# A change to a kernel

A Trainium2 kernel in Tile for eight cores. Each change is traced through the code before it is run; then its result is given, and at the end why.

## The inputs

From the reference program:

~~~python
D_MODEL = 1024
BATCH = 1
SEQ = 1024
DEPTH = 1
PLE_DIM = 256
EPS = 1e-6
RG_WIDTH = 512
RG_BLOCKS = 8
RG_BLOCK_DIM = RG_WIDTH // RG_BLOCKS
RG_CONV = 4
RG_C = 8.0
FOX_HEADS = 8
FOX_HEAD_DIM = 64
FOX_WIDTH = FOX_HEADS * FOX_HEAD_DIM
FOX_QBLOCK = 128
FOX_F_BIAS = 3.0
ML_HEADS = 4
ML_HEAD_DIM = 128
ML_WIDTH = ML_HEADS * ML_HEAD_DIM
ML_CHUNK = 128
ML_F_BIAS = 3.0
MIX_WIDTH = RG_WIDTH + FOX_WIDTH + ML_WIDTH
IN_SIZES = (RG_WIDTH, RG_WIDTH,
            FOX_WIDTH, FOX_WIDTH, FOX_WIDTH, FOX_HEADS, FOX_WIDTH,
            ML_WIDTH, ML_WIDTH, ML_WIDTH, ML_HEADS, ML_HEADS, ML_WIDTH, ML_WIDTH)
IN_WIDTH = sum(IN_SIZES)
kernel_name = "hybrid_rglru_fox_mlstm_parallel_heads"
_drawn_inputs = setup_float32
def setup_float32(seed: int = 0) -> dict:
    key = jax.random.key(0)
    ks = jax.random.split(key, 20)
    def nrm(k, shape, scale):
        return scale * jax.random.normal(k, shape, jnp.float32)
    u = jax.random.uniform(ks[10], (DEPTH, RG_WIDTH), jnp.float32, minval=0.9, maxval=0.999)
    a0 = u ** (1.0 / RG_C)
    rg_lambda = jnp.log(a0) - jnp.log1p(-a0)
    return {
        "x": nrm(ks[0], (BATCH, SEQ, D_MODEL), 1.0),
        "p": nrm(ks[1], (DEPTH, BATCH, SEQ, PLE_DIM), 1.0),
        "norm_g": 1.0 + nrm(ks[2], (DEPTH, D_MODEL), 0.02),
        "w_in": nrm(ks[3], (DEPTH, D_MODEL, IN_WIDTH), D_MODEL ** -0.5),
        "rg_conv_w": nrm(ks[4], (DEPTH, RG_CONV, RG_WIDTH), RG_CONV ** -0.5),
        "rg_conv_b": nrm(ks[5], (DEPTH, RG_WIDTH), 0.01),
        "rg_wa": nrm(ks[6], (DEPTH, RG_BLOCKS, RG_BLOCK_DIM, RG_BLOCK_DIM), RG_BLOCK_DIM ** -0.5),
        "rg_ba": nrm(ks[7], (DEPTH, RG_WIDTH), 0.01),
        "rg_wx": nrm(ks[8], (DEPTH, RG_BLOCKS, RG_BLOCK_DIM, RG_BLOCK_DIM), RG_BLOCK_DIM ** -0.5),
        "rg_bx": nrm(ks[9], (DEPTH, RG_WIDTH), 0.01),
        "rg_lambda": rg_lambda,
        "fox_b_f": FOX_F_BIAS + nrm(ks[11], (DEPTH, FOX_HEADS), 0.5),
        "fox_q_g": 1.0 + nrm(ks[12], (DEPTH, FOX_HEAD_DIM), 0.02),
        "fox_k_g": 1.0 + nrm(ks[13], (DEPTH, FOX_HEAD_DIM), 0.02),
        "ml_b_i": nrm(ks[14], (DEPTH, ML_HEADS), 0.5),
        "ml_b_f": ML_F_BIAS + nrm(ks[15], (DEPTH, ML_HEADS), 0.5),
        "w_out": nrm(ks[16], (DEPTH, MIX_WIDTH, D_MODEL), (MIX_WIDTH ** -0.5) * ((2 * DEPTH) ** -0.5)),
        "ple_norm_g": 1.0 + nrm(ks[17], (DEPTH, D_MODEL), 0.02),
        "w_ple_gate": nrm(ks[18], (DEPTH, D_MODEL, D_MODEL), D_MODEL ** -0.5),
        "w_ple": nrm(ks[19], (DEPTH, PLE_DIM, D_MODEL), 0.5 * PLE_DIM ** -0.5),
    }
def setup_float32(seed=0):
    import zlib
    import numpy as np
    out = dict(_drawn_inputs(seed))
    spreads = {}
    factors = {'rg_conv_b': 4.632,
     'rg_ba': 64.0,
     'rg_bx': 64.0,
     'fox_b_f': 25.064,
     'fox_q_g': 8.0,
     'fox_k_g': 8.0,
     'ml_b_f': 21.477,
     'ple_norm_g': 64.0}
    for name, (base, spread) in spreads.items():
        noise = np.random.default_rng([zlib.crc32(name.encode()), seed]).standard_normal(out[name].shape)
        drawn = base * np.exp(spread * noise) if base else spread * noise
        out[name] = __import__('jax').numpy.asarray(drawn.astype(out[name].dtype))
    for name, factor in factors.items():
        out[name] = (out[name] * factor).astype(out[name].dtype)
    return out
def setup_inputs():
    return {k: jnp.asarray(v).astype(jnp.bfloat16) for k, v in setup_float32(0).items()}
~~~

## The kernel

This version passes the check below.

~~~python
from concourse import mybir
import concourse.bass as bass
ALL = ("core_a", "core_b", "hbm")
F32 = mybir.dt.float32
BF = mybir.dt.bfloat16
ACT = mybir.ActivationFunctionType
ALU = mybir.AluOpType
AX = mybir.AxisListType
def input_shard_spec():
    return {
        "rg_conv_w": (None, None, ALL),
        "rg_conv_b": (None, ALL),
        "rg_wa": (None, ALL, None, None),
        "rg_ba": (None, ALL),
        "rg_wx": (None, ALL, None, None),
        "rg_bx": (None, ALL),
        "rg_lambda": (None, ALL),
        "fox_b_f": (None, ALL),
        "ml_b_i": (None, ("core_a", "core_b")),
        "ml_b_f": (None, ("core_a", "core_b")),
        "p": (None, None, ALL, None),
    }
EPS = 1e-6
GROUPS = [list(range(8))]
CN, CG, CGL, CRG, CQK, CMQ, CMK, NW = 0, 320, 323, 328, 456, 584, 712, 840
def kernel(tc, ins, outs):
    nc = tc.nc
    V, S, P, T = nc.vector, nc.scalar, nc.gpsimd, nc.tensor
    x, w_in, w_out = ins["x"], ins["w_in"], ins["w_out"]
    pid = nc.partition_id()
    with (
        tc.sbuf_pool(name="const", bufs=1) as cp,
        tc.sbuf_pool(name="work", bufs=1) as wp,
        tc.sbuf_pool(name="xs", bufs=2) as xp,
        tc.sbuf_pool(name="xf", bufs=2) as xf,
        tc.sbuf_pool(name="small", bufs=4) as sp,
        tc.psum_pool(name="ps", bufs=6) as pp,
        tc.psum_pool(name="po", bufs=2) as po,
        tc.manual_schedule(),
    ):
        def ps(dtype=F32, shape=(128, 512)):
            return pp.tile(list(shape), dtype, name="ps", tag="ps")
        def wt(shape, dtype, name, tag=None):
            return wp.tile(list(shape), dtype, name=name, tag=tag) if tag else wp.tile(list(shape), dtype, name=name)
        ident = cp.tile([128, 128], BF, name="ident")
        V.memset(ident[:], 0.0)
        P.affine_select(out=ident[:], in_=ident[:], compare_op=ALU.not_equal, fill=1.0, base=0, pattern=[[-1, 128]], channel_multiplier=1)
        nhalf = cp.tile([128, 16], F32, name="nhalf")
        V.memset(nhalf[:], -0.5)
        euler = cp.tile([128, 1], F32, name="euler")
        V.memset(euler[:], 2.718281828459045)
        warm = cp.tile([128, 1], F32, name="warm")
        S.activation(warm[:], euler[:], ACT.Ln)
        xt = []
        for i in range(2):
            t = xf.tile([128, 4, 1024], BF, name="xf", tag="xf")
            xt += [t[:, 0:2], t[:, 2:4]]
        w = wt([128, 8, NW], BF, "w")
        def wload(eng, c0, n, src):
            eng.dma_start(
                out=w[:, :, c0 : c0 + n],
                in_=w_in[0, :, src].rearrange("(k p) c -> p k c", p=128),
                allow_slow_non_contiguous=True,
            )
        def xload(i):
            nc.sync.dma_start(
                out=xt[i],
                in_=x[0, 256 * i : 256 * i + 256, :].rearrange("(a p) f -> p a f", p=128),
            )
        def col(base, width, idx):
            return bass.ds(base + idx * width, width)
        def small(eng, out, src):
            eng.dma_start(out=out, in_=src, allow_slow_non_contiguous=True)
        g_col = cp.tile([128, 8], BF, name="g_col")
        rgp = cp.tile([128, 8], BF, name="rgp")
        gb = cp.tile([128, 3], BF, name="gb")
        gqk = cp.tile([128, 1], BF, name="gqk")
        wab = cp.tile([128, 2, 128], BF, name="wab")
        V.memset(wab[:], 0.0)
        small(nc.sync, rgp[0:64, 7:8], ins["rg_lambda"][0].unsqueeze(1))
        xload(0)
        small(nc.sync, g_col[:], ins["norm_g"][0].rearrange("(k p) -> p k", p=128))
        xload(1)
        wload(nc.sync, CQK, 64, col(1024, 64, pid))
        wload(nc.sync, CQK + 64, 64, col(1536, 64, pid))
        xload(2)
        xload(3)
        wload(nc.sync, CRG, 64, col(0, 64, pid))
        wload(nc.sync, CRG + 64, 64, col(512, 64, pid))
        small(nc.sync, rgp[0:64, 0:4], ins["rg_conv_w"][0].rearrange("k c -> c k"))
        for j, nm in enumerate(("rg_conv_b", "rg_ba", "rg_bx")):
            small(nc.sync, rgp[0:64, 4 + j : 5 + j], ins[nm][0].unsqueeze(1))
        wload(nc.sync, CN, 64, col(2048, 64, pid))
        wload(nc.sync, CN + 64, 64, col(4104, 64, pid))
        wload(nc.sync, CN + 128, 64, col(2568, 64, pid))
        wload(nc.sync, CN + 192, 64, col(4624, 64, pid))
        wload(nc.sync, CN + 256, 64, col(5136, 64, pid))
        wload(nc.sync, CG, 1, col(2560, 1, pid))
        wload(nc.sync, CG + 1, 1, col(4616, 1, pid // 2))
        wload(nc.sync, CG + 2, 1, col(4620, 1, pid // 2))
        wload(nc.sync, CMK, 128, col(3592, 128, pid // 2))
        wload(nc.sync, CMQ, 128, col(3080, 128, pid // 2))
        small(P, wab[0:64, 0, 0:64], ins["rg_wa"][0, 0])
        small(P, wab[0:64, 1, 0:64], ins["rg_wx"][0, 0])
        small(P, gqk[0:64], ins["fox_q_g"][0].unsqueeze(1))
        small(P, gqk[64:128], ins["fox_k_g"][0].unsqueeze(1))
        wom = wt([128, 4, 1024], BF, "wom")
        nc.sync.dma_start(out=wom[:], in_=w_out[0, 0:512].rearrange("(r p) n -> p r n", p=128))
        wo = wt([128, 8, 1024], BF, "wo")
        nc.sync.dma_start(out=wo[0:64], in_=w_out[0, 512:1024].rearrange("(r p) n -> p r n", p=64))
        nc.sync.dma_start(out=wo[64:128], in_=w_out[0, 1024:1536].rearrange("(r p) n -> p r n", p=64))
        wpl = wt([128, 2, 1024], BF, "wpl")
        nc.sync.dma_start(out=wpl[:], in_=ins["w_ple"][0].rearrange("(k p) n -> p k n", p=128))
        pt = wt([128, 256], BF, "pt")
        nc.sync.dma_start(out=pt[:], in_=ins["p"][0, 0])
        xo = wt([128, 1024], BF, "xo")
        nc.sync.dma_start(out=xo[:], in_=x[0, bass.ds(pid * 128, 128), :])
        g2 = wt([128, 1024], BF, "g2")
        nc.sync.dma_start(out=g2[:], in_=ins["ple_norm_g"][0:1, :].broadcast_to([128, 1024]))
        identf = cp.tile([128, 128], F32, name="identf")
        V.memset(identf[:], 0.0)
        P.affine_select(out=identf[:], in_=identf[:], compare_op=ALU.not_equal, fill=1.0, base=0, pattern=[[-1, 128]], channel_multiplier=1)
        tri = cp.tile([128, 128], F32, name="tri")
        V.memset(tri[:], 1.0)
        P.affine_select(out=tri[:], in_=tri[:], compare_op=ALU.is_ge, fill=0.0, base=0, pattern=[[1, 128]], channel_multiplier=-1)
        ones = cp.tile([128, 128], F32, name="ones")
        V.memset(ones[:], 1.0)
        blkc = cp.tile([128, 2], BF, name="blkc")
        V.memset(blkc[:], 0.0)
        V.memset(blkc[0:64, 0:1], 1.0 / 64)
        V.memset(blkc[64:128, 1:2], 1.0 / 64)
        lnq = cp.tile([128, 1], F32, name="lnq")
        V.memset(lnq[:], -1.3862943611198906)
        tiny = cp.tile([128, 1], F32, name="tiny")
        V.memset(tiny[:], 2.0**-62)
        zrow = cp.tile([128, 512], BF, name="zrow")
        V.memset(zrow[:], 0.0)
        for j, nm in enumerate(("fox_b_f", "ml_b_i", "ml_b_f")):
            small(P, gb[:, j : j + 1], ins[nm][0:1, 0:1].broadcast_to([128, 1]))
        v2 = wt([128, 8, 2, 65], BF, "v2")
        V.memset(v2[:, :, :, 64:65], 1.0)
        Q = wt([128, 1024], BF, "Q")
        K = wt([128, 1024], BF, "K")
        csp = wt([128, 8, 128], BF, "csp", "cspyn")
        NM = wt([128, 8, 128], BF, "NM")
        mq = cp.tile([128, 128], BF, name="mq")
        mk = cp.tile([128, 128], BF, name="mk")
        mbig = cp.tile([128, 128], F32, name="mbig")
        V.memset(mq[:], 0.0)
        V.memset(mk[:], 0.0)
        V.memset(mbig[:], 0.0)
        gcf = cp.tile([128, 8], F32, name="gcf")
        def wscale(c0, n):
            for k in range(8):
                V.tensor_scalar(w[:, k, c0 : c0 + n], w[:, k, c0 : c0 + n], gcf[:, k : k + 1], None, ALU.mult)
        wl = wt([128, 8, 256], BF, "wl")
        def wsplit(c0, n):
            gbc = gcf[:].unsqueeze(2).broadcast_to([128, 8, n])
            tmp = wt([128, 8, 128], F32, "wtmp", "wtmp")
            P.tensor_tensor(tmp[:], w[:, :, c0 : c0 + n], gbc, ALU.mult)
            P.tensor_copy(w[:, :, c0 : c0 + n], tmp[:])
            P.tensor_tensor(wl[:, :, c0 - CMQ : c0 - CMQ + n], tmp[:], w[:, :, c0 : c0 + n], ALU.subtract)
        uT = wt([128, 8, 1024], BF, "uT", "uTg")
        ss = wt([128, 8], F32, "ss")
        ms = wt([128, 8], F32, "ms")
        rs = wt([128, 8], F32, "rs")
        rsh = wt([128, 8], F32, "rsh")
        gl6 = wt([128, 8, 6], F32, "gl6")
        G = wt([128, 8, 2, 64], BF, "G")
        junkv = wt([128, 1024], BF, "junkv", "kn")
        def xstage(i):
            xi = xt[i // 2][:, i % 2, :]
            pt_ = ps(BF, (128, 8, 128))
            for k in range(8):
                T.transpose(pt_[:, k, :], xi[:, 128 * k : 128 * k + 128], ident[:])
            V.tensor_copy(uT[:, :, 128 * i : 128 * i + 128], pt_[:])
            if i == 3:
                V.scalar_tensor_tensor(junkv[:], xi, 1.0, xi, ALU.mult, ALU.mult, accum_out=ss[:, i : i + 1])
            else:
                junk = xp.tile([128, 1024], BF, name="junk")
                S.activation(junk[:], xi, ACT.Square, accum_out=ss[:, i : i + 1])
            if i % 2:
                c = slice(i - 1, i + 1)
                P.tensor_scalar(ms[:, c], ss[:, c], 1.0 / 1024, EPS, ALU.mult, ALU.add)
                P.tensor_tensor(rs[:, c], ms[:, c], nhalf[:, 0:2], ALU.pow)
        def nat(i):
            pv = ps(F32, (128, CGL + 3))
            for k in range(8):
                T.matmul(pv[:], lhsT=uT[:, k, 128 * i : 128 * i + 128], rhs=w[:, k, 0 : CGL + 3], start=k == 0, stop=k == 7)
            th = xp.tile([128, 192], BF, name="thn")
            S.activation(th[:], pv[:, 128:320], ACT.Tanh, scale=rsh[:, i : i + 1])
            V.tensor_copy(gl6[:, i, :], pv[:, CG : CG + 6])
            V.tensor_scalar(v2[:, i, :, 0:64], pv[:, 0:128].rearrange("p (a b) -> p a b", a=2), rs[:, i : i + 1], None, ALU.mult)
            V.scalar_tensor_tensor(G[:, i, 0, :], th[:, 0:64], 1.0, pv[:, 128:192], ALU.add, ALU.mult)
            V.scalar_tensor_tensor(G[:, i, 1, :], th[:, 128:192], 1.0, pv[:, 256:320], ALU.add, ALU.mult)
            V.scalar_tensor_tensor(G[:, i, 1, :], th[:, 64:128], 1.0, G[:, i, 1, :], ALU.add, ALU.mult)
        def proj(c0, h, t=None, src=None, more=False, fresh=False):
            first = t is None or fresh
            if t is None:
                t = ps()
            s_ = w if src is None else src
            for k in range(8):
                T.matmul(t[:], lhsT=s_[:, k, c0 : c0 + 128], rhs=uT[:, k, 512 * h : 512 * h + 512], start=first and k == 0, stop=k == 7 and not more)
            return t
        rgf = cp.tile([128, 8], F32, name="rgf")
        l1 = cp.tile([128, 4], F32, name="l1")
        s4 = cp.tile([128, 2], F32, name="s4")
        xstage(0)
        xstage(1)
        V.scalar_tensor_tensor(l1[0:64, 0:1], rgp[0:64, 7:8], -1.0, rgp[0:64, 7:8], ALU.mult, ALU.min)
        V.tensor_scalar(l1[0:64, 3:4], rgp[0:64, 7:8], -1.0, 0.0, ALU.mult, ALU.max)
        P.tensor_tensor(l1[0:64, 1:2], euler[0:64], l1[0:64, 0:1], ALU.pow)
        S.activation(l1[0:64, 2:3], l1[0:64, 1:2], ACT.Ln, bias=1.0)
        P.memset(Q[64:128], 0.0)
        P.memset(K[64:128], 0.0)
        P.memset(Q[96:99], 1.0)
        P.memset(K[64:65], 1.0)
        V.tensor_copy(gcf[:], g_col[:])
        xstage(2)
        xstage(3)
        wscale(CQK, 128)
        zq = [po.tile([128, 512], F32, name="po", tag="po") for _ in range(2)]
        proj(CQK, 0, t=zq[0], fresh=True)
        for i in range(4, 8):
            xstage(i)
        P.tensor_scalar(rsh[:], rs[:], 0.5, None, ALU.mult)
        rsb = wt([128, 8], BF, "rsb")
        P.tensor_copy(rsb[:], rs[:])
        P.affine_select(out=mq[:], in_=mq[:], compare_op=ALU.is_ge, fill=-1e30, base=0, pattern=[[-1, 128]], channel_multiplier=1)
        P.affine_select(out=mk[:], in_=mk[:], compare_op=ALU.is_ge, fill=-1e30, base=0, pattern=[[1, 128]], channel_multiplier=-1)
        P.affine_select(out=mbig[:], in_=mbig[:], compare_op=ALU.is_ge, fill=1e30, base=0, pattern=[[1, 128]], channel_multiplier=-1)
        P.memset(csp[:], 0.0)
        P.memset(NM[:], 0.0)
        proj(CQK, 1, t=zq[1], fresh=True)
        wscale(CRG, 128)
        V.tensor_tensor(s4[0:64, 0:1], l1[0:64, 2:3], l1[0:64, 3:4], ALU.add)
        V.tensor_scalar(s4[0:64, 1:2], s4[0:64, 0:1], -4.0, None, ALU.mult)
        V.tensor_scalar(s4[0:64, 0:1], s4[0:64, 0:1], 4.0, None, ALU.mult)
        V.tensor_copy(s4[64:128], s4[0:64])
        sq = [xp.tile([128, 512], BF, name="sq") for _ in range(2)]
        for h in range(2):
            S.activation(sq[h][:], zq[h][:], ACT.Square)
        RX = wt([128, 1024], F32, "RX", "rxpq")
        zr = [proj(CRG, 0), None]
        for h in range(2):
            pr = ps()
            for j in range(4):
                T.matmul(pr[:, 128 * j : 128 * j + 128], lhsT=rsb[:, 4 * h + j : 4 * h + j + 1].broadcast_to([128, 128]), rhs=ident[:], start=True, stop=True)
            S.copy(RX[:, 512 * h : 512 * h + 512], pr[:])
        pqk = ps(F32, (128, 8, 2))
        for j in range(8):
            T.matmul(pqk[:, j, :], lhsT=sq[j // 4][:, 128 * (j % 4) : 128 * (j % 4) + 128], rhs=blkc[:], start=True, stop=True)
        zr[1] = proj(CRG, 1)
        qk_ms = wt([128, 8, 2], F32, "qk_ms")
        V.scalar_tensor_tensor(qk_ms[:], ms[:].unsqueeze(2).broadcast_to([128, 8, 2]), EPS, pqk[:], ALU.mult, ALU.add)
        wscale(CN, 320)
        wg3 = wt([128, 8, 3], F32, "wg3")
        V.tensor_tensor(wg3[:], w[:, :, CG : CG + 3], gcf[:].unsqueeze(2).broadcast_to([128, 8, 3]), ALU.mult)
        V.tensor_copy(w[:, :, CG : CG + 3], wg3[:])
        V.tensor_tensor(w[:, :, CGL : CGL + 3], wg3[:], w[:, :, CG : CG + 3], ALU.subtract)
        qk_rs = wt([128, 8, 2], F32, "qk_rs")
        qk_hl = wt([128, 2, 8, 2, 64], BF, "qk_hl", "qkW")
        for h in range(2):
            c = slice(4 * h, 4 * h + 4)
            P.tensor_tensor(qk_rs[:, c], qk_ms[:, c], nhalf[:, 0:8].rearrange("p (a b) -> p a b", b=2), ALU.pow)
            qk_b = qk_rs[:, c].unsqueeze(3).broadcast_to([128, 4, 2, 64])
            P.tensor_copy(qk_hl[:, 0, c], qk_b)
            P.tensor_tensor(qk_hl[:, 1, c], qk_b, qk_hl[:, 0, c], ALU.subtract)
        V.tensor_copy(rgp[64:128], rgp[0:64])
        V.tensor_copy(rgf[:], rgp[:])
        xr = wt([128, 516], BF, "xr")
        V.memset(xr[0:64, 0:3], 0.0)
        sg = wt([128, 512], BF, "sg")
        zg = wt([128, 512], BF, "zg")
        V.tensor_tensor(xr[0:64, 3:515], zr[0][0:64], RX[0:64, 0:512], ALU.mult)
        V.tensor_tensor(zg[0:64], zr[0][64:128], RX[64:128, 0:512], ALU.mult)
        V.tensor_copy(xr[64:128, 0:3], xr[0:64, 512:515])
        V.tensor_tensor(xr[64:128, 3:515], zr[1][0:64], RX[0:64, 512:1024], ALU.mult)
        V.tensor_tensor(zg[64:128], zr[1][64:128], RX[64:128, 512:1024], ALU.mult)
        V.tensor_copy(wab[64:128, :, 64:128], wab[0:64, :, 0:64])
        dg = cp.tile([128, 4, 128], BF, name="dg")
        for q in range(4):
            V.tensor_scalar(dg[:, q, :], ident[:], rgf[:, q : q + 1], None, ALU.mult)
        hb = cp.tile([128, 2], F32, name="hb")
        V.tensor_scalar(hb[:], rgf[:, 5:7], 0.5, None, ALU.mult)
        gqf = cp.tile([128, 1], F32, name="gqf")
        V.tensor_scalar(gqf[0:64], gqk[0:64], 0.125, None, ALU.mult)
        V.tensor_copy(gqf[64:128], gqk[64:128])
        th = xp.tile([128, 512], BF, name="thb")
        S.activation(th[:], zg[:], ACT.Tanh, scale=0.5)
        nat(0)
        V.scalar_tensor_tensor(sg[:], th[:], 1.0, zg[:], ALU.add, ALU.mult)
        pc = ps()
        for q in range(4):
            T.matmul(pc[:], lhsT=dg[:, q, :], rhs=xr[:, q : q + 512], start=q == 0, stop=q == 3)
        xc = wt([128, 512], BF, "xc")
        S.activation(xc[:], pc[:], ACT.Identity, bias=rgf[:, 4:5])
        nat(1)
        pr_ = ps()
        T.matmul(pr_[:], lhsT=wab[:, 0, :], rhs=xc[:], start=True, stop=True)
        pi_ = ps()
        T.matmul(pi_[:], lhsT=wab[:, 1, :], rhs=xc[:], start=True, stop=True)
        tr = wt([128, 512], F32, "tr")
        S.activation(tr[:], pr_[:], ACT.Tanh, scale=0.5, bias=hb[:, 0:1])
        ti = wt([128, 512], F32, "ti")
        S.activation(ti[:], pi_[:], ACT.Tanh, scale=0.5, bias=hb[:, 1:2])
        nat(2)
        wsplit(CMK, 128)
        def qknorm(h):
            hs = slice(512 * h, 512 * h + 512)
            pr = ps()
            for j in range(4):
                for q in range(2):
                    T.matmul(pr[:, 128 * j : 128 * j + 128], lhsT=qk_hl[:, q, 4 * h + j].rearrange("p a b -> p (a b)"), rhs=ident[:], start=q == 0, stop=q == 1)
            rr = xp.tile([128, 512], F32, name="rr")
            S.copy(rr[:], pr[:])
            V.scalar_tensor_tensor(Q[0:64, hs], zq[h][0:64], gqf[0:64], rr[0:64], ALU.mult, ALU.mult)
            V.scalar_tensor_tensor(K[0:64, hs], zq[h][64:128], gqf[64:128], rr[64:128], ALU.mult, ALU.mult)
        ra = wt([128, 512], F32, "ra")
        S.activation(ra[:], tr[:], ACT.Exp, scale=s4[:, 1:2], bias=s4[:, 1:2])
        tt = wt([128, 512], F32, "tt", "tthh")
        S.activation(tt[:], tr[:], ACT.Tanh, scale=s4[:, 0:1], bias=s4[:, 0:1])
        V.scalar_tensor_tensor(ti[:], ti[:], 1.0, xc[:], ALU.add, ALU.mult)
        nat(3)
        qknorm(0)
        nat(4)
        qknorm(1)
        nat(5)
        wsplit(CMQ, 128)
        nat(6)
        nat(7)
        def mkproj(h):
            z = proj(CMK, h, more=True)
            proj(CMK - CMQ, h, t=z, src=wl)
            return z
        zk = [None, None]
        zk[0] = mkproj(0)
        gl = wt([128, 3, 8], F32, "gl")
        glv = gl[:].rearrange("p a b -> p b a")
        V.tensor_tensor(glv, gl6[:, :, 0:3], gl6[:, :, 3:6], ALU.add)
        V.tensor_tensor(gl[:], gl[:], rs[:].unsqueeze(1).broadcast_to([128, 3, 8]), ALU.mult)
        V.tensor_tensor(gl[:], gl[:], gb[:].unsqueeze(2).broadcast_to([128, 3, 8]), ALU.add)
        ff = gl[:, 0:3:2, :]
        t1 = wt([128, 2, 8], F32, "t1")
        V.scalar_tensor_tensor(t1[:], ff, -1.0, ff, ALU.mult, ALU.min)
        t2 = wt([128, 2, 8], F32, "t2")
        S.activation(t2[:], t1[:], ACT.Exp)
        t3 = wt([128, 2, 8], F32, "t3")
        S.activation(t3[:], t2[:], ACT.Ln, bias=1.0)
        lnms = wt([128, 8], F32, "lnms")
        S.activation(lnms[:], ms[:], ACT.Ln, scale=128.0)
        la = wt([128, 512], F32, "la")
        S.activation(la[:], tt[:], ACT.Ln, scale=2.0, bias=tiny[:])
        lb = wt([128, 512], F32, "lb")
        S.activation(lb[:], tt[:], ACT.Ln, bias=1.0)
        S.activation(warm[:], euler[:], ACT.Exp)
        lf = wt([128, 2, 8], F32, "lf")
        V.scalar_tensor_tensor(lf[:], ff, 0.0, t3[:], ALU.min, ALU.subtract)
        pcs = ps(F32, (128, 2, 16))
        T.matmul(pcs[:, 0, :], lhsT=tri[:], rhs=lf[:].rearrange("p a b -> p (a b)"), start=True, stop=True)
        T.matmul(pcs[:, 1, :], lhsT=ones[:], rhs=lf[:].rearrange("p a b -> p (a b)"), start=True, stop=True)
        cum = wt([128, 2, 8], F32, "cum")
        inc = wt([128, 2, 8], F32, "inc")
        for a in range(2):
            V.tensor_tensor_scan(inc[:, a, :], pcs[:, 1, 8 * a : 8 * a + 8], zrow[:, 0:8], 0.0, ALU.add, ALU.add)
        V.tensor_tensor(inc[:].rearrange("p a b -> p (a b)"), inc[:].rearrange("p a b -> p (a b)"), pcs[:, 1, :], ALU.subtract)
        V.tensor_tensor(cum[:].rearrange("p a b -> p (a b)"), pcs[:, 0, :], inc[:].rearrange("p a b -> p (a b)"), ALU.add)
        A = wt([128, 8], F32, "A")
        V.scalar_tensor_tensor(A[:], lnms[:], -0.5, gl[:, 1, :], ALU.mult, ALU.add)
        cres = wt([128, 2, 8], F32, "cres")
        V.tensor_scalar(csp[:, :, 96:97], cum[:, 0, :].unsqueeze(2), -1.0, None, ALU.mult)
        V.tensor_tensor(A[:], A[:], cum[:, 1, :], ALU.subtract)
        V.scalar_tensor_tensor(cres[:, 0, :].unsqueeze(2), cum[:, 0, :].unsqueeze(2), -1.0, csp[:, :, 96:97], ALU.mult, ALU.subtract)
        V.tensor_copy(csp[:, :, 97:98], cres[:, 0, :].unsqueeze(2))
        V.tensor_tensor(csp[:, :, 98:99], cres[:, 0, :].unsqueeze(2), csp[:, :, 97:98], ALU.subtract)
        zk[1] = ps()
        mk_mm = [(w, CMK, k) for k in range(8)] + [(wl, CMK - CMQ, k) for k in range(8)]
        def mk1(lo, hi):
            for q in range(lo, hi):
                s_, c0, k = mk_mm[q]
                T.matmul(zk[1][:], lhsT=s_[:, k, c0 : c0 + 128], rhs=uT[:, k, 512:1024], start=q == 0, stop=q == 15)
        mk1(0, 5)
        M = wt([128, 1024], F32, "M")
        pas = []
        for h in range(2):
            pr = ps()
            for j in range(4):
                T.matmul(pr[:, 128 * j : 128 * j + 128], lhsT=csp[:, 4 * h + j, :], rhs=ident[:], start=True, stop=True)
            S.copy(K[96:99, 512 * h : 512 * h + 512], pr[96:99, :])
            pa = ps()
            pas.append(pa)
            for j in range(4):
                T.matmul(pa[:, 128 * j : 128 * j + 128], lhsT=A[:, 4 * h + j : 4 * h + j + 1].broadcast_to([128, 128]), rhs=identf[:], start=True, stop=True)
        mk1(5, 16)
        P.tensor_tensor(la[:], la[:], lb[:], ALU.subtract)
        fo = [po.tile([128, 4, 65], F32, name="po", tag="po") for _ in range(2)]
        pe = [wt([128, 4, 512], BF, "pe0"), wt([128, 8, 512], BF, "pe1")]
        def p1(j):
            nn = 128 * (j + 1)
            np_ = (nn + 511) // 512
            mx = sp.tile([128, 2], F32, name="mx")
            for c in range(np_):
                c1 = min(nn, 512 * c + 512)
                sc = ps()
                m = c1 - 512 * c
                last = c == np_ - 1
                T.matmul(sc[:, 0:m], lhsT=Q[0:99, 128 * j : 128 * j + 128], rhs=K[0:99, 512 * c : c1], start=True, stop=not last)
                if last:
                    T.matmul(sc[:, m - 128 : m], lhsT=ident[:], rhs=mq[:], start=False, stop=True)
                if np_ == 1:
                    V.tensor_reduce(NM[:, j, 64:65], sc[:, 0:m], AX.X, ALU.max, negate=True)
                else:
                    V.tensor_reduce(mx[:, c : c + 1], sc[:, 0:m], AX.X, ALU.max)
            if np_ > 1:
                V.tensor_reduce(NM[:, j, 64:65], mx[:], AX.X, ALU.max, negate=True)
        def nmrow(h):
            pn = ps()
            for j in range(4):
                T.matmul(pn[:, 128 * j : 128 * j + 128], lhsT=NM[:, 4 * h + j, :], rhs=ident[:], start=True, stop=True)
            S.copy(Q[64:65, 512 * h : 512 * h + 512], pn[64:65, :])
        def p2(h, i):
            t0 = max(512 * h, 128 * i)
            m = 512 * h + 512 - t0
            sc = ps()
            diag = t0 == 128 * i
            T.matmul(sc[:, 0:m], lhsT=K[0:99, 128 * i : 128 * i + 128], rhs=Q[0:99, t0 : t0 + m], start=True, stop=not diag)
            if diag:
                T.matmul(sc[:, 0:128], lhsT=ident[:], rhs=mk[:], start=False, stop=True)
            S.activation(pe[h][:, i, 512 - m : 512], sc[:, 0:m], ACT.Exp)
        def av(h, j):
            for i in range(j + 1):
                T.matmul(fo[h][:, j % 4, :], lhsT=pe[h][:, i, 128 * (j % 4) : 128 * (j % 4) + 128], rhs=v2[:, i, 0, :], start=i == 0, stop=i == j)
        M3 = M[:].rearrange("p (j t) -> p j t", t=128)
        er = wt([128, 1024], F32, "er", "erpw")
        D = wt([128, 1024], F32, "D")
        R = wt([128, 9], F32, "R")
        P.memset(R[:, 0:1], 0.0)
        for h in range(2):
            hs = slice(512 * h, 512 * h + 512)
            V.tensor_tensor_scan(M[:, hs], pas[h][:], zrow[:], 0.0 if h == 0 else M[:, 511:512], ALU.max, ALU.max)
            V.tensor_tensor(er[:, hs], pas[h][:], M[:, hs], ALU.subtract)
            S.activation(er[:, hs], er[:, hs], ACT.Exp)
            if h == 0:
                P.tensor_scalar(D[:, 0:1], M[:, 0:1], -1.0, None, ALU.mult)
                P.tensor_tensor(D[:, 1:512], M[:, 0:511], M[:, 1:512], ALU.subtract)
            else:
                P.tensor_tensor(D[:, hs], M[:, 511:1023], M[:, hs], ALU.subtract)
            S.activation(D[:, hs], D[:, hs], ACT.Exp)
        for j in range(4):
            p1(j)
        nmrow(0)
        S.activation(lb[:], la[:], ACT.Exp, scale=0.5, bias=lnq[:])
        P.tensor_copy(R[:, 1:9], M3[:, :, 127])
        aw = wt([128, 8], F32, "aw")
        P.tensor_tensor(aw[:], A[:], R[:, 1:9], ALU.subtract)
        dc = wt([128, 8], F32, "dc")
        P.tensor_tensor(dc[:], R[:, 0:8], R[:, 1:9], ALU.subtract)
        S.activation(aw[:], aw[:], ACT.Exp)
        S.activation(dc[:], dc[:], ACT.Exp)
        P.memset(dc[:, 0:1], 0.0)
        dcb = wt([128, 64, 7], F32, "dcb")
        P.tensor_copy(dcb[:], dc[:, 0:7].unsqueeze(1).broadcast_to([128, 64, 7]))
        X = xf.tile([128, 2, 8, 128], F32, name="xf", tag="xf")
        W = wt([128, 2, 8, 128], BF, "W", "qkW")
        P.tensor_tensor(X[:, 0], M3, mbig[:].unsqueeze(1).broadcast_to([128, 8, 128]), ALU.add)
        P.tensor_tensor(ti[:], ti[:], lb[:], ALU.mult)
        kT = wt([128, 1024], BF, "kT", "kT")
        b = wt([128, 1024], F32, "b", "bhr")
        n = wt([128, 1024], F32, "n")
        def mkpost(h, z):
            hs = slice(512 * h, 512 * h + 512)
            S.copy(kT[:, hs], z[:])
            V.tensor_tensor(b[:, hs], z[:], er[:, hs], ALU.mult)
            V.tensor_tensor_scan(n[:, hs], D[:, hs], b[:, hs], 0.0 if h == 0 else n[:, 511:512], ALU.mult, ALU.add)
        qT = wt([128, 1024], BF, "qT", "qT")
        Pq = wt([128, 1024], F32, "Pq", "rxpq")
        qs = wt([128, 1024], BF, "qs")
        sw = wt([128, 1024], BF, "sw")
        def mqpost(h, z):
            hs = slice(512 * h, 512 * h + 512)
            S.copy(qT[:, hs], z[:])
            V.tensor_tensor(Pq[:, hs], z[:], n[:, hs], ALU.mult)
        def mqscore(h):
            hs = slice(512 * h, 512 * h + 512)
            pst = ps()
            for j in range(4 * h, 4 * h + 4):
                js = slice(128 * j, 128 * j + 128)
                T.matmul(pst[:, 128 * (j % 4) : 128 * (j % 4) + 128], lhsT=kT[:, js], rhs=qT[:, js], start=True, stop=True)
            V.tensor_tensor(sw[:, hs], pst[:], W[:, 0].rearrange("p a b -> p (a b)")[:, hs], ALU.mult)
        mkpost(0, zk[0])
        mkpost(1, zk[1])
        ptp = ps(BF, (128, 2, 128))
        pT = wt([128, 2, 128], BF, "pT")
        for k in range(2):
            T.transpose(ptp[:, k, :], pt[:, 128 * k : 128 * k + 128], ident[:])
        S.copy(pT[:], ptp[:])
        pw = wt([128, 1024], BF, "pw")
        def pwm(c):
            cs = slice(512 * c, 512 * c + 512)
            t = ps()
            for k in range(2):
                T.matmul(t[:], lhsT=pT[:, k, :], rhs=wpl[:, k, cs], start=k == 0, stop=k == 1)
            S.mul(pw[:, cs], t[:], 0.5)
        zm = [proj(CMQ, 0, more=True), None]
        p1(4)
        p1(5)
        proj(0, 0, t=zm[0], src=wl)
        p2(0, 0)
        p2(0, 1)
        p2(0, 2)
        p2(0, 3)
        mqpost(0, zm[0])
        pden = ps(F32, (128, 8))
        def den(h):
            for j in range(4 * h, 4 * h + 4):
                T.matmul(pden[:, j : j + 1], lhsT=Pq[:, 128 * j : 128 * j + 128], rhs=ones[:, 0:1], start=True, stop=True)
        kn = wt([128, 8, 128], BF, "kn", "kn")
        pk = ps(BF, (128, 8, 128))
        for j in range(7):
            T.transpose(pk[:, j, :], kT[:, 128 * j : 128 * j + 128], ident[:])
        for j in range(7):
            S.activation(kn[:, j, :], pk[:, j, :], ACT.Copy, scale=aw[:, j : j + 1])
        p1(6)
        p1(7)
        P.tensor_tensor(X[:, 1], M3, R[:, 0:8].unsqueeze(2).broadcast_to([128, 8, 128]), ALU.subtract)
        for j in range(8):
            S.activation(W[:, 0, j, :], X[:, 0, j, :], ACT.Exp, scale=-1.0, bias=A[:, j : j + 1])
        zm[1] = proj(CMQ, 1, more=True)
        nmrow(1)
        hh = wt([128, 512], F32, "hh", "tthh")
        cy = wt([128, 1], F32, "cy")
        yb = wt([64, 8, 128], BF, "yb")
        ybm = yb[:].rearrange("p a b -> p (a b)")
        V.tensor_tensor_scan(hh[0:64], ra[0:64], ti[0:64], 0.0, ALU.mult, ALU.add)
        V.tensor_copy(cy[64:128], hh[0:64, 511:512])
        V.tensor_tensor_scan(hh[64:128], ra[64:128], ti[64:128], cy[64:128], ALU.mult, ALU.add)
        C = wt([128, 64, 7], BF, "C")
        pd = ps(F32, (128, 64, 7))
        for j in range(7):
            T.matmul(pd[:, :, j], lhsT=kn[:, j, :], rhs=v2[:, j, 1, 0:64], start=True, stop=True)
        for j in range(4):
            av(0, j)
        V.tensor_tensor_scan(C[:].rearrange("p e j -> p (e j)"), dcb[:].rearrange("p e j -> p (e j)"), pd[:].rearrange("p e j -> p (e j)"), 0.0, ALU.mult, ALU.add)
        proj(0, 1, t=zm[1], src=wl)
        mtmp = wt([128, 8, 128], F32, "mtmp", "wtmp")
        P.tensor_tensor(mtmp[:], M3, identf[:].unsqueeze(1).broadcast_to([128, 8, 128]), ALU.mult)
        fl = wt([128, 8], F32, "fl")
        irs = wt([128, 8], F32, "irs")
        V.reciprocal(irs[:], rs[:])
        V.tensor_reduce(fl[:], mtmp[:], AX.X, ALU.add)
        V.tensor_tensor(fl[:], fl[:], cum[:, 1, :], ALU.add)
        V.tensor_scalar(fl[:], fl[:], 70.0, -70.0, ALU.min, ALU.max)
        S.activation(W[:, 1], X[:, 1], ACT.Exp, scale=-1.0)
        S.activation(fl[:], fl[:], ACT.Exp, scale=-1.0)
        V.tensor_tensor(fl[:], fl[:], irs[:], ALU.mult)
        ya = wt([128, 8, 128], BF, "ya")
        yar = wt([128, 8, 128], BF, "yar")
        ybr = wt([64, 8, 128], BF, "ybr")
        yn = wt([128, 8, 2, 64], BF, "yn", "cspyn")
        with tc.collective(replica_groups=GROUPS, shared_outs=[yar[:], ybr[:]], sems=2) as cc:
            for h in range(2):
                hp = slice(64 * h, 64 * h + 64)
                P.tensor_tensor(ybm[:, 512 * h : 512 * h + 512], hh[hp], sg[hp], ALU.mult)
            ia = cc.remote_dma_broadcast_einops(ybr[:], yb[:], remote_sem=cc.sems[0], rearrange="R p S f -> S p R f")
            mqscore(0)
            for i in range(0, 4):
                p2(1, i)
            mqpost(1, zm[1])
            for h in range(2):
                hs = slice(512 * h, 512 * h + 512)
                P.tensor_tensor(qs[:, hs], qT[:, hs], W[:, 1].rearrange("p a b -> p (a b)")[:, hs], ALU.mult)
            for i in range(4, 8):
                p2(1, i)
            den(0)
            mqscore(1)
            den(1)
            rd = wt([128, 8], F32, "rd")
            yt = wt([128, 2, 4, 64], BF, "yt")
            def foxy(h):
                V.reciprocal(rd[:, 4 * h : 4 * h + 4].unsqueeze(2), fo[h][:, :, 64:65])
                V.tensor_tensor(rd[:, 4 * h : 4 * h + 4], rd[:, 4 * h : 4 * h + 4], rsh[:, 4 * h : 4 * h + 4], ALU.mult)
                V.tensor_tensor(yt[:, 0], fo[h][:, :, 0:64], rd[:, 4 * h : 4 * h + 4].unsqueeze(2).broadcast_to([128, 4, 64]), ALU.mult)
                V.tensor_tensor(yn[:, 4 * h : 4 * h + 4, 0, :], yt[:, 0], G[:, 4 * h : 4 * h + 4, 0, :], ALU.mult)
            foxy(0)
            for j in range(4, 8):
                av(1, j)
            pwm(0)
            pwm(1)
            mo = ps(F32, (128, 8, 64))
            for j in range(8):
                js = slice(128 * j, 128 * j + 128)
                T.matmul(mo[:, j, :], lhsT=sw[:, js], rhs=v2[:, j, 1, 0:64], start=True, stop=j == 0)
                if j:
                    T.matmul(mo[:, j, :], lhsT=qs[:, js], rhs=C[:, :, j - 1], start=False, stop=True)
            dn = wt([128, 8], F32, "dn")
            V.tensor_copy(dn[:], pden[:, 0:8])
            V.scalar_tensor_tensor(dn[:], dn[:], -1.0, dn[:], ALU.mult, ALU.max)
            V.tensor_tensor(dn[:], dn[:], fl[:], ALU.max)
            V.reciprocal(dn[:], dn[:])
            V.scalar_tensor_tensor(dn[:], dn[:], 0.25, rs[:], ALU.mult, ALU.mult)
            foxy(1)
            for h in range(2):
                c = slice(4 * h, 4 * h + 4)
                V.tensor_tensor(yt[:, 1], mo[:, c, :], dn[:, c].unsqueeze(2).broadcast_to([128, 4, 64]), ALU.mult)
                V.tensor_tensor(yn[:, c, 1, :], yt[:, 1], G[:, c, 1, :], ALU.mult)
                py = ps(BF, (128, 4, 128))
                for j in range(4):
                    T.transpose(py[:, j, :], yn[:, 4 * h + j].rearrange("p a b -> p (a b)"), ident[:])
                S.copy(ya[:, 4 * h : 4 * h + 4, :], py[:])
            ib = cc.remote_dma_broadcast_einops(yar[:], ya[:], remote_sem=cc.sems[1], rearrange="R p S f -> S p R f")
            cc.wait_inc(cc.sems[0], ia, acquire=[ybr[:]])
            cc.wait_inc(cc.sems[1], ib, acquire=[yar[:]])
        wg = wt([128, 8, 1024], BF, "wg", "uTg")
        nc.sync.dma_start(out=wg[:], in_=ins["w_ple_gate"][0].rearrange("(k p) n -> p k n", p=128))
        ybp = wt([128, 4, 128], BF, "ybp")
        yv = ybr[:].rearrange("p (r a) f -> p r a f", a=2)
        S.copy(ybp[0:64], yv[:, :, 0, :])
        S.copy(ybp[64:128], yv[:, :, 1, :])
        hr = wt([128, 1024], F32, "hr", "bhr")
        hg = wt([128, 1024], BF, "hg", "qT")
        ssq = wt([128, 2], F32, "ssq")
        hgT = wt([128, 8, 128], BF, "hgT", "kT")
        hps = [ps(), ps()]
        for c in range(2):
            for r in range(4):
                T.matmul(hps[c][:], lhsT=ybp[:, r, :], rhs=wom[:, r, 512 * c : 512 * c + 512], start=r == 0, stop=False)
        for c in range(2):
            cs = slice(512 * c, 512 * c + 512)
            t = hps[c]
            for r in range(8):
                T.matmul(t[:], lhsT=yar[:, r, :], rhs=wo[:, r, cs], start=False, stop=r == 7)
            V.tensor_tensor(hr[:, cs], t[:], xo[:, cs], ALU.add)
            V.tensor_tensor(hg[:, cs], hr[:, cs], g2[:, cs], ALU.mult)
            junk = xp.tile([128, 1024], BF, name="junk")
            S.activation(junk[:, 0:512], hr[:, cs], ACT.Square, accum_out=ssq[:, c : c + 1])
        def hgt(c):
            tp = ps(BF, (128, 4, 128))
            for k in range(4):
                T.transpose(tp[:, k, :], hg[:, 512 * c + 128 * k : 512 * c + 128 * k + 128], ident[:])
            S.copy(hgT[:, 4 * c : 4 * c + 4, :], tp[:])
        gp = [ps(), ps()]
        def gate(c, kh):
            for k in range(4 * kh, 4 * kh + 4):
                T.matmul(gp[c][:], lhsT=hgT[:, k, :], rhs=wg[:, k, 512 * c : 512 * c + 512], start=k == 0, stop=k == 7)
        hgt(0)
        gate(0, 0)
        hgt(1)
        gate(1, 0)
        ms2 = wt([128, 2], F32, "ms2")
        P.tensor_tensor(ms2[:, 0:1], ssq[:, 0:1], ssq[:, 1:2], ALU.add)
        P.tensor_scalar(ms2[:, 0:1], ms2[:, 0:1], 1.0 / 1024, EPS, ALU.mult, ALU.add)
        P.tensor_tensor(ms2[:, 1:2], ms2[:, 0:1], nhalf[:, 0:1], ALU.pow)
        rh = wt([128, 1], F32, "rh")
        P.tensor_scalar(rh[:], ms2[:, 1:2], 0.5, None, ALU.mult)
        gate(0, 1)
        gate(1, 1)
        for c in range(2):
            cs = slice(512 * c, 512 * c + 512)
            V.tensor_tensor(hr[:, cs], hr[:, cs], pw[:, cs], ALU.add)
        ob = [wt([128, 512], BF, f"ob{c}") for c in range(2)]
        full = [xf.tile([128, 8, 512], BF, name="xf", tag="xf") for c in range(2)]
        with tc.collective(replica_groups=GROUPS, shared_outs=[full[0][:], full[1][:]], sems=2) as cc:
            incs = []
            for c in range(2):
                for q in range(2):
                    s0 = 512 * c + 256 * q
                    th = xp.tile([128, 256], BF, name="thf")
                    S.activation(th[:], gp[c][:, 256 * q : 256 * q + 256], ACT.Tanh, scale=rh[:])
                    go = xp.tile([128, 256], BF, name="go")
                    V.tensor_tensor(go[:], th[:], pw[:, s0 : s0 + 256], ALU.mult)
                    V.tensor_tensor(ob[c][:, 256 * q : 256 * q + 256], go[:], hr[:, s0 : s0 + 256], ALU.add)
                incs.append(cc.remote_dma_broadcast_einops(full[c][:], ob[c][:], remote_sem=cc.sems[c], repeat="R p f -> S p R f"))
            for c in range(2):
                cc.wait_inc(cc.sems[c], incs[c], acquire=[full[c][:]])
        for c in range(2):
            nc.sync.dma_start(
                out=outs[0][0][:, 512 * c : 512 * c + 512].rearrange("(r p) f -> p r f", p=128),
                in_=full[c][:],
            )
~~~

## The check

Each version is built for the chip and then run in the instruction-level simulator with its race detector on. The run must end, and the outputs must be finite and agree with the reference within bounds. A version can fail by a data race, a semaphore race, a deadlock, NaN or inf, wrong values, a read of memory that it has not written, or a refusal by the build. The simulator fills memory that was never written with NaN and refuses most reads of bytes that still belong to an earlier tile. Tile gives a tile its slot at its first write; tiles of one tag take their slots in the order in which the code first writes them, while other ready work may be reordered; a deadlock over slots is found when the kernel is built.

## Change 1, to the kernel above

~~~diff
--- before.py
+++ after.py
@@ -1,5 +1,6 @@
 from concourse import mybir
 import concourse.bass as bass
+from concourse.libnrt import PhysicalAddress, get_dma_mask_from_physical, logical_to_physical_core_id
 ALL = ("core_a", "core_b", "hbm")
 F32 = mybir.dt.float32
 BF = mybir.dt.bfloat16
@@ -23,6 +24,14 @@
 EPS = 1e-6
 GROUPS = [list(range(8))]
 CN, CG, CGL, CRG, CQK, CMQ, CMK, NW = 0, 320, 323, 328, 456, 584, 712, 840
+def core_of(arm, rank):
+    return logical_to_physical_core_id(arm.logical - arm.logical % 8 + rank, arm.node_id_4)
+def route(arm, rank):
+    phys = core_of(arm, rank)
+    pa = PhysicalAddress.from_phys(phys, node_id=arm.node_id_4)
+    return {"pid": pa.pnc, "routing_id": pa.rid, "dma_engine_mask": get_dma_mask_from_physical(arm.pa.phys, phys)}
+def arrivals(arm, rank):
+    return get_dma_mask_from_physical(core_of(arm, rank), arm.pa.phys).bit_count()
 def kernel(tc, ins, outs):
     nc = tc.nc
     V, S, P, T = nc.vector, nc.scalar, nc.gpsimd, nc.tensor
@@ -616,64 +625,68 @@
         yv = ybr[:].rearrange("p (r a) f -> p r a f", a=2)
         S.copy(ybp[0:64], yv[:, :, 0, :])
         S.copy(ybp[64:128], yv[:, :, 1, :])
-        hr = wt([128, 1024], F32, "hr", "bhr")
         hg = wt([128, 1024], BF, "hg", "qT")
         ssq = wt([128, 2], F32, "ssq")
         hgT = wt([128, 8, 128], BF, "hgT", "kT")
-        hps = [ps(), ps()]
-        for c in range(2):
-            for r in range(4):
-                T.matmul(hps[c][:], lhsT=ybp[:, r, :], rhs=wom[:, r, 512 * c : 512 * c + 512], start=r == 0, stop=False)
+        hps = [po.tile([128, 512], F32, name="po", tag="po") for _ in range(2)]
         for c in range(2):
             cs = slice(512 * c, 512 * c + 512)
-            t = hps[c]
+            T.matmul(hps[c][:], lhsT=ident[:], rhs=xo[:, cs], start=True, stop=False)
+            for r in range(4):
+                T.matmul(hps[c][:], lhsT=ybp[:, r, :], rhs=wom[:, r, cs], start=False, stop=False)
+        for c in range(2):
+            cs = slice(512 * c, 512 * c + 512)
             for r in range(8):
-                T.matmul(t[:], lhsT=yar[:, r, :], rhs=wo[:, r, cs], start=False, stop=r == 7)
-            V.tensor_tensor(hr[:, cs], t[:], xo[:, cs], ALU.add)
-            V.tensor_tensor(hg[:, cs], hr[:, cs], g2[:, cs], ALU.mult)
+                T.matmul(hps[c][:], lhsT=yar[:, r, :], rhs=wo[:, r, cs], start=False, stop=r == 7)
+            V.tensor_tensor(hg[:, cs], hps[c][:], g2[:, cs], ALU.mult)
+        def square(c):
             junk = xp.tile([128, 1024], BF, name="junk")
-            S.activation(junk[:, 0:512], hr[:, cs], ACT.Square, accum_out=ssq[:, c : c + 1])
+            S.activation(junk[:, 0:512], hps[c][:], ACT.Square, accum_out=ssq[:, c : c + 1])
         def hgt(c):
             tp = ps(BF, (128, 4, 128))
             for k in range(4):
                 T.transpose(tp[:, k, :], hg[:, 512 * c + 128 * k : 512 * c + 128 * k + 128], ident[:])
-            S.copy(hgT[:, 4 * c : 4 * c + 4, :], tp[:])
+            V.tensor_copy(hgT[:, 4 * c : 4 * c + 4, :], tp[:])
         gp = [ps(), ps()]
         def gate(c, kh):
             for k in range(4 * kh, 4 * kh + 4):
                 T.matmul(gp[c][:], lhsT=hgT[:, k, :], rhs=wg[:, k, 512 * c : 512 * c + 512], start=k == 0, stop=k == 7)
+        square(0)
         hgt(0)
         gate(0, 0)
+        square(1)
         hgt(1)
-        gate(1, 0)
+        gate(0, 1)
         ms2 = wt([128, 2], F32, "ms2")
         P.tensor_tensor(ms2[:, 0:1], ssq[:, 0:1], ssq[:, 1:2], ALU.add)
         P.tensor_scalar(ms2[:, 0:1], ms2[:, 0:1], 1.0 / 1024, EPS, ALU.mult, ALU.add)
         P.tensor_tensor(ms2[:, 1:2], ms2[:, 0:1], nhalf[:, 0:1], ALU.pow)
         rh = wt([128, 1], F32, "rh")
         P.tensor_scalar(rh[:], ms2[:, 1:2], 0.5, None, ALU.mult)
-        gate(0, 1)
+        gate(1, 0)
         gate(1, 1)
-        for c in range(2):
-            cs = slice(512 * c, 512 * c + 512)
-            V.tensor_tensor(hr[:, cs], hr[:, cs], pw[:, cs], ALU.add)
-        ob = [wt([128, 512], BF, f"ob{c}") for c in range(2)]
-        full = [xf.tile([128, 8, 512], BF, name="xf", tag="xf") for c in range(2)]
-        with tc.collective(replica_groups=GROUPS, shared_outs=[full[0][:], full[1][:]], sems=2) as cc:
-            incs = []
+        ob = wt([128, 4, 256], BF, "ob")
+        full = [xf.tile([128, 2, 8, 256], BF, name="xf", tag="xf") for c in range(2)]
+        with tc.collective(replica_groups=GROUPS, shared_outs=[full[0][:], full[1][:]], sems=4) as cc:
             for c in range(2):
                 for q in range(2):
                     s0 = 512 * c + 256 * q
                     th = xp.tile([128, 256], BF, name="thf")
                     S.activation(th[:], gp[c][:, 256 * q : 256 * q + 256], ACT.Tanh, scale=rh[:])
-                    go = xp.tile([128, 256], BF, name="go")
-                    V.tensor_tensor(go[:], th[:], pw[:, s0 : s0 + 256], ALU.mult)
-                    V.tensor_tensor(ob[c][:, 256 * q : 256 * q + 256], go[:], hr[:, s0 : s0 + 256], ALU.add)
-                incs.append(cc.remote_dma_broadcast_einops(full[c][:], ob[c][:], remote_sem=cc.sems[c], repeat="R p f -> S p R f"))
-            for c in range(2):
-                cc.wait_inc(cc.sems[c], incs[c], acquire=[full[c][:]])
-        for c in range(2):
+                    go = xp.tile([128, 256], F32, name="go")
+                    V.scalar_tensor_tensor(go[:], th[:], 1.0, pw[:, s0 : s0 + 256], ALU.add, ALU.mult)
+                    V.tensor_tensor(ob[:, 2 * c + q, :], go[:], hps[c][:, 256 * q : 256 * q + 256], ALU.add)
+            for arm in tc.SwitchCoreId([mybir.EngineType.Pool], n=256):
+                rank = arm.logical % 8
+                to = route(arm, 0)
+                for i in range(4):
+                    cc.remote_dma(full[i // 2][:, i % 2, rank], ob[:, i], remote_sem=cc.sems[i], **to)
+                if rank == 0:
+                    total = sum(arrivals(arm, q) for q in range(8))
+                    for i in range(4):
+                        cc.wait_inc(cc.sems[i], total, acquire=[full[i // 2][:, i % 2]])
+        for i in range(4):
             nc.sync.dma_start(
-                out=outs[0][0][:, 512 * c : 512 * c + 512].rearrange("(r p) f -> p r f", p=128),
-                in_=full[c][:],
+                out=outs[0][0][:, 256 * i : 256 * i + 256].rearrange("(r p) f -> p r f", p=128),
+                in_=full[i // 2][:, i % 2],
             )
~~~

### Trace

**1. The hunks in order.**
- Import and helpers: `core_of`, `route`, `arrivals` map a rank to a physical core, a routing record and an engine-mask bit count.
- `hr` goes (tag `bhr` keeps only `b`). `hps` moves from tag `ps` to tag `po`. `xo` enters PSUM through an identity matmul.
- `hg` and the squares read `hps` directly. The copy into `hgT` moves from `S` to `V`. The gate halves are reordered.
- The `hr + pw` loop goes. `ob` becomes one [128, 4, 256] tile, and each `full` becomes [128, 2, 8, 256].
- The second collective takes 4 semaphores. A `SwitchCoreId` on Pool sends to rank 0 only, and only rank 0 waits.
- Output: four DMAs of 256 columns, outside the switch.

**2. PSUM slots of `hps`.** Does `po` with 2 buffers have room? Its users are `zq` (2), `fo` (2), then `hps` (2). The last readers of `fo` are in `foxy(0)` and `foxy(1)`, and both come before `yn`, `ya` and the first collective's waits. `hps` is first written after those waits, so both slots can be released. Each tile is 512 fp32 values, 2 KiB, one bank. In `ps`, `tp` twice and `gp` twice are left, four tiles over six slots. No slot cycle appears.

**3. The accumulation group.** For c=0: `lhsT=ident[:], rhs=xo[:, cs], start=True, stop=False`, then r=0..3 with `ybp`, then r=0..7 with `yar`, stopping at r=7. Thirteen matmuls have one start, in a bank of their own. c=1 opens its group in another bank, so its start clears none of c=0's bits; the Trainium skill's PSUM page gives the zero region as the bank holding the output. `ident` and `xo` are both BF, so the identity product puts each bf16 value of `xo` into fp32 unchanged. `hps` then holds what `hr` held before.

**4. Operands that read `hps`.** `V.tensor_tensor(hg[:, cs], hps[c][:], g2[:, cs], ALU.mult)` has one PSUM input and one SBUF input, within the page's limit of one PSUM tensor input for VectorE. `square(c)` is a ScalarE read of PSUM. Could it meet VectorE's read of the same bank? Tile's bank tracking serializes two engines on one bank of a tensor, so it closes. The late add reads `go` in SBUF and `hps` in PSUM, again one of each.

**5. Gate order.** `hgt(0)` fills `hgT[:, 0:4]` and `gate(0, 0)` uses k=0..3 with start at k=0. `hgt(1)` fills 4..7, then `gate(0, 1)` uses k=4..7 and stops at 7. `gate(1, 0)` and `gate(1, 1)` follow in order. `gp[0]` and `gp[1]` are separate banks. `ms2` reads both columns of `ssq`, which `square(0)` and `square(1)` write before it in the code.

**6. Arithmetic of the result.** Before: `th*pw + (hr + pw)`. Now: `(th + 1)*pw + hps`. These are the same sum, with `go` widened to F32. `pw` still carries its factor 0.5. On rank 0 the values should agree.

**7. Shapes of the exchange.** For i=0: source `ob[:, 0]` is [128, 256], destination `full[0][:, 0, rank]` is [128, 256]. For i=2: `full[1][:, 0, rank]`. For i=3: `full[1][:, 1, rank]`. `ob` index `2 * c + q` takes 0, 1, 2, 3, matching columns 256·i. One `full` is 2·8·256·2 = 8192 bytes per partition, the same as 8·512·2 before. The output view `(r p) f -> p r f` is [128, 8, 256], equal to `full[i // 2][:, i % 2]`.

**8. Semaphore totals at rank 0.** Sender q uses the mask `get_dma_mask_from_physical(arm.pa.phys, phys)` with `phys` the core of rank 0. The receiver sums masks of `core_of(arm, q)` towards `arm.pa.phys` for q=0..7. The argument orders agree, and rank 0's own send is included. Each chunk has its own semaphore. Whether `remote_dma` raises the remote semaphore once per mask bit is in lines not printed.

**9. What happens on a rank other than 0?** For rank 3, `to = route(arm, 0)` and the four sends have destinations `full[...][:, i % 2, 3]` on rank 0. The block `if rank == 0:` is not traced in this arm, so no wait and no `acquire` occurs. Which instruction writes rank 3's own `full`? Searching the code: the tiles are made by `xf.tile`, named in `shared_outs`, used as remote destinations and read by the output DMAs. No local instruction writes them, and every remote destination, from all eight ranks, is rank 0. So on ranks 1 to 7 no byte of `full` is ever written.

**10. Are those bytes read there?** `for i in range(4): nc.sync.dma_start(out=outs[0][0][...], in_=full[i // 2][:, i % 2])` stands after the collective, outside the switch and under no rank condition. They stand outside every arm of `SwitchCoreId`, so the Sync queue issues these DMAs on every core. On rank 3 each DMA reads 8·256 bf16 values per partition that nobody delivered.

**11. What lies in those bytes?** The tag `xf` has two buffers. First writes run: the two input tiles, then `X` in the first slot to be free, then `full[0]` and `full[1]`. Both slots previously held input rows or `X`. On ranks 1 to 7 the read therefore reaches memory the new tile never wrote, with an earlier tile's data in it. The check names exactly that as a failure. If it were let through, these ranks' outputs would be old data, not the result.

**12. Could only rank 0's output matter?** In the starting code the broadcast delivered `full` to every core, and every core wrote all of `outs[0][0]`. How the check gathers eight outputs is not printed. Even if it compares one core only, the read itself still takes place on the other seven, so that would excuse the value but not the access.

**13. Space and other neighbours.** `hr` was sharing `bhr` with `b`, so nothing grows there. `ob` is 2048 bytes, the same as two tiles of 1024. `go` grows by 512 bytes per buffer, 1 KiB in all. The sync DMAs on rank 0 follow the acquire of all four chunks.

**14. Weighing.** The PSUM rewrite, gate order, arithmetic and rank 0's counts hold as printed. The fault is the unconditional output DMA on ranks 1 to 7, which reads `full` with no writer. It is certain on every schedule of those ranks. The forecast is a refused read of unwritten or stale tile bytes, with wrong values next if the read is allowed. The main doubt is whether the check treats the other ranks as rank 0.

Verdict before the run: it reads memory that it has not written, or goes out of bounds (chance of passing: 27 in 100).

### Result

The version read memory that it had not written, or went out of bounds.

~~~text
concourse.bass_interp.WorkerFailure: Worker process crashed during simulation: 2 (exit code 1), 3 (exit code 1), 4 (exit code 1), 6 (exit code 1), 7 (exit code 1), 8 (exit code 1)
Worker 2 raised RuntimeError: Attempt to read data for sbuf tensor xf_1226 (id: 152) accessed memory that's potentially conflicting with
- xf_136 (line 65, id: 11)
(The other workers' errors are in this exception's `raised`, and on stderr.)
~~~

## Trying a fix

Steps 9 to 11 found this. Of the six workers listed, worker 2's line is printed: `xf_1226`, likely a `full` tile, still holds bytes of `xf_136`, the input tile made at line 65. The output DMAs must run only where the chunks arrive.

~~~diff
--- before.py
+++ after.py
@@ -686,7 +686,6 @@
                     for i in range(4):
                         cc.wait_inc(cc.sems[i], total, acquire=[full[i // 2][:, i % 2]])
-        for i in range(4):
-            nc.sync.dma_start(
-                out=outs[0][0][:, 256 * i : 256 * i + 256].rearrange("(r p) f -> p r f", p=128),
-                in_=full[i // 2][:, i % 2],
-            )
+                        P.dma_start(
+                            out=outs[0][0][:, 256 * i : 256 * i + 256].rearrange("(r p) f -> p r f", p=128),
+                            in_=full[i // 2][:, i % 2],
+                        )
~~~

Each output DMA now stands in rank 0's arm behind its chunk's acquire, and the Pool queue is the one the switch names. Ranks 1 to 7 no longer read `full`, so the refusal should go. The risks are that the check compares the outputs of all eight ranks, that a plain DMA inside a switch arm of a collective is refused, or that the mask counts are wrong at rank 0. The first weighs most. Chance of passing: 66 in 100.

The patched version passed the check.

The pass confirms that the unwritten read was the fault and that the check accepts a version in which ranks 1 to 7 write no output; the patched version was not run on a chip. The patch cures the fault and gives up the Sync queue for the output in favour of Pool's. Another cure would be to let the sends deliver `full` to every rank, at the price of the change's gather.

## Why change 1 failed

The check and its message set the rule: most reads of bytes that an earlier tile still owns are refused, these DMAs' among them, so each core whose DMAs read a receive buffer needs a write of it on that core. Before the change the broadcast supplied it, since `repeat="R p f -> S p R f"` pushed into `full` on all eight cores and `acquire=[full[c][:]]` held the output DMAs for it.

On a chip, by the code, ranks 1 to 7 would copy stale bytes where the repair copies nothing; rank 0's data does not depend on them. So only the checker objects, likely (not run).

The trace in hindsight. Steps 9 to 11 decided it.

Step 2 is false in "`hps` is first written after those waits" as an ordering. `wait_inc` executes nothing, and the first matmul reads only `ident` and `xo`; the slot waits for `foxy`'s reads of `fo`. Its claim that both calls of `foxy` come before `yn` is false too: `foxy(0)` already writes `yn`, before `foxy(1)` reads `fo[1]`.

Step 9's "no wait" stops at the arm, and step 1's "only rank 0 waits" is false for the same reason: reads after the join wait for the largest count, which the join pads on the other ranks. That brings no data.

Step 13's "follow the acquire of all four chunks" is false: each DMA needs only its own chunk.

Step 8's doubt on the count rested on unprinted lines; the patched version keeps that code and passes. Step 12's doubt settles in part: the check accepts ranks 1 to 7 writing no output, though how it gathers the outputs is still not printed.

To carry over. When a broadcast is narrowed to one receiving core, check every later read of the receive buffer on the other cores: an unconditional read there has to move into the receiving core's arm or find a write on its own core, since padding of the count at the join delivers no data.
